# A change to a kernel

A Trainium2 kernel in raw Bass. Each change is traced through the code before it is run; then its result is given, and at the end why.

## The inputs

From the reference program:

~~~python
D_MODEL = 2048
BATCH = 1
SEQ = 128
DEPTH = 1
DEC_BATCH = 1
DEC_SEQ = 512
PAST_LEN = 256
GRID_W = 64
N_HEADS = 16
Q_LORA = 512
KV_LORA = 256
D_NOPE = 128
D_ROPE = 64
D_V = 128
ROPE_FREQS = D_ROPE // 4
ROPE_BASE = 10000.0
Q_BLOCK = 128
GM_WIDTH = 2048
GM_GROUPS = 8
GM_GC = GM_WIDTH // GM_GROUPS
CHUNK = 128
N_EXPERTS = 16
D_FF_EXPERT = D_MODEL // 2
EC_FACTOR = 2
IN_SPLITS = (Q_LORA, KV_LORA, D_ROPE, GM_WIDTH, GM_WIDTH, D_MODEL, D_MODEL)
IN_WIDTH = sum(IN_SPLITS)
EPS = 1e-6
kernel_name = "hybrid_mla_gmlp_ec_diffusion_step"
_drawn_inputs = setup_inputs
def setup_inputs(seed: int = 0) -> dict:
    key = jax.random.key(seed)
    ks = jax.random.split(key, 32)
    f = jnp.float32
    nrm = lambda k, shape, s: jax.random.normal(k, shape, f) * s
    L, D, H = DEPTH, D_MODEL, N_HEADS
    return {
        'x_prompt': nrm(ks[0], (BATCH, SEQ, D), 1.0),
        'x_sample': nrm(ks[1], (DEC_BATCH, DEC_SEQ, D), 1.0),
        'c': nrm(ks[2], (DEC_BATCH, D), 1.0),
        'cache_ckv': nrm(ks[3], (DEC_BATCH, L, PAST_LEN, KV_LORA), 1.0),
        'cache_krope': nrm(ks[4], (DEC_BATCH, L, PAST_LEN, D_ROPE), 1.0),
        'c_ctx': nrm(ks[5], (D,), 1.0),
        'g_attn': 1.0 + nrm(ks[6], (L, D), 0.02),
        'g_ffn': 1.0 + nrm(ks[7], (L, D), 0.02),
        'w_ada': nrm(ks[8], (L, D, 6 * D), 0.5 * D ** -0.5),
        'b_ada': nrm(ks[9], (L, 6 * D), 0.02),
        'w_in': nrm(ks[10], (L, D, IN_WIDTH), D ** -0.5),
        'g_qa': 1.0 + nrm(ks[11], (L, Q_LORA), 0.02),
        'w_qb': nrm(ks[12], (L, Q_LORA, H * (D_NOPE + D_ROPE)), Q_LORA ** -0.5),
        'g_kv': 1.0 + nrm(ks[13], (L, KV_LORA), 0.02),
        'w_uk': nrm(ks[14], (L, KV_LORA, H, D_NOPE), KV_LORA ** -0.5),
        'w_uv': nrm(ks[15], (L, KV_LORA, H, D_V), KV_LORA ** -0.5),
        'w_o_mla': nrm(ks[16], (L, H * D_V, D), (H * D_V) ** -0.5),
        'g_sgu': 1.0 + nrm(ks[17], (L, GM_WIDTH), 0.02),
        'w_s': nrm(ks[18], (L, GM_GROUPS, CHUNK, CHUNK), CHUNK ** -0.5),
        'b_s': 1.0 + nrm(ks[19], (L, GM_GROUPS, CHUNK), 0.02),
        'w_o_gm': nrm(ks[20], (L, GM_WIDTH, D), GM_WIDTH ** -0.5),
        'w_out': nrm(ks[21], (L, D, D), D ** -0.5),
        'w_router': nrm(ks[22], (L, D, N_EXPERTS), D ** -0.5),
        'w_e1': nrm(ks[23], (L, N_EXPERTS, D, D_FF_EXPERT), D ** -0.5),
        'w_e3': nrm(ks[24], (L, N_EXPERTS, D, D_FF_EXPERT), D ** -0.5),
        'w_e2': nrm(ks[25], (L, N_EXPERTS, D_FF_EXPERT, D), D_FF_EXPERT ** -0.5),
        'g_final': 1.0 + nrm(ks[26], (D,), 0.02),
    }
def setup_inputs(seed=0):
    import zlib
    import numpy as np
    out = dict(_drawn_inputs(seed))
    spreads = {}
    factors = {'cache_ckv': 8.0,
     'cache_krope': 8.0,
     'g_attn': 2.893,
     'g_ffn': 8.0,
     'g_qa': 8.0,
     'w_qb': 2.703,
     'g_kv': 2.708,
     'w_uk': 3.105,
     'g_sgu': 8.0,
     'b_s': 8.0,
     'g_final': 2.896}
    for name, (base, spread) in spreads.items():
        noise = np.random.default_rng([zlib.crc32(name.encode()), seed]).standard_normal(out[name].shape)
        drawn = base * np.exp(spread * noise) if base else spread * noise
        out[name] = __import__('jax').numpy.asarray(drawn.astype(out[name].dtype))
    for name, factor in factors.items():
        out[name] = (out[name] * factor).astype(out[name].dtype)
    return out
~~~

## The kernel

This version passes the check below. Parts that the changes do not touch are left out, as marked.

~~~python
from contextlib import ExitStack
import numpy as np
import concourse.bass as bass
from concourse import mybir
ALU = mybir.AluOpType
ACT = mybir.ActivationFunctionType
AX = mybir.AxisListType
F32 = mybir.dt.float32
F32R = mybir.dt.float32r
U32 = mybir.dt.uint32
P = 128
D = 2048
KT = D // P
N_CTX, N_LAT = 128, 512
N_TOK = N_CTX + N_LAT
TT = N_TOK // P
N_PAST = 256
Q_LORA, KV_LORA, D_ROPE = 512, 256, 64
HEADS, D_NOPE, D_V = 16, 128, 128
D_Q = D_NOPE + D_ROPE
ROPE_FREQS = D_ROPE // 4
# ... lines 22 to 24 left out
EXPERTS, D_FF = 16, D // 2
CAP_LAT, CAP_CTX = 2 * N_LAT // EXPERTS, 2 * N_CTX // EXPERTS
SLOTS = CAP_LAT + CAP_CTX
NC = 512
KG = 4
PIECE = KG * NC
# ... lines 31 to 34 left out
SM_SCALE = float(D_NOPE + D_ROPE) ** -0.5
# ... lines 36 to 41 left out
        self.hi, self.split, self.used = sem(f"{name}_hi"), sem(f"{name}_split"), sem(f"{name}_used")
        self.n_stage, self.n_w = n_stage, n_w
class Map:
    def __init__(self, nc, at):
        self.nc, self.at = nc, at
    def new(self, name, shape, dtype):
        size = 4 * int(np.prod(shape[1:]))
        t = self.nc.alloc_sbuf_tensor_at(name, list(shape), dtype, offset=self.at)
        self.at += (size + 31) // 32 * 32
        assert self.at <= SBUF_TO, (name, self.at)
        return t
def phase_semaphores(ctx, nc, M):
    made = []
    ctx.callback(lambda: M.finished.append(made))
    def sem(name):
        made.append(nc.alloc_semaphore(name))
        return made[-1]
# ... lines 59 to 72 left out
def product(pe, out, x_hi, x_lo, w_hi, w_lo, first, last):
    pe.matmul(out, x_hi, w_hi, start=first, stop=False)
    pe.matmul(out, x_hi, w_lo, start=False, stop=False)
    return pe.matmul(out, x_lo, w_hi, start=False, stop=last)
def pool_wait(pool, sem, value, passed):
    pool.wait_ge(sem, value)
    pool.sem_inc(passed, 1)
def x_tile(I, t):
    return I["x_prompt"][0] if t == 0 else I["x_sample"][0, bass.ts(t - 1, P), :]
def dense_piece(pe, st, n, g, wslot, W, x_hi, x_lo, acc, acc_ready, acc_free, evacuated, width=NC):
# ... lines 83 to 99 left out
def phase_front(nc, M, I, W, O):
    m = Map(nc, M.phase_at)
    hT_at = m.at
    M.hT_hi = m.new("hT_hi", [P, KT, N_TOK], F32R)
    M.hT_lo = m.new("hT_lo", [P, KT, N_TOK], F32R)
    M.hT_end = m.at
# ... lines 106 to 115 left out
    M.qk_at = m.at
# ... lines 117 to 132 left out
    M.qaT_hi, M.qaT_lo = (m.new(f"qaT_{h}", [P, KG, N_TOK], F32R) for h in ("hi", "lo"))
    m.at = kr_at
    M.krT_hi, M.krT_lo = (m.new(f"krT_{h}", [P, N_KEY], F32R) for h in ("hi", "lo"))
# ... lines 136 to 141 left out
    m.at = kr_at + 2 * 4 * N_KEY
# ... lines 143 to 149 left out
    shift = m.new("mod_shift", [P, KG, 2, 2, 2], F32)
    st = m.new("x_stats", [P, 4, TT], F32)
# ... lines 152 to 157 left out
    M.hw_raw = Map(nc, W.at).new("hw_raw", [P, 2, HW_ALL], F32)
    first = Map(nc, M.phase_at)
    M.ckvT = first.new("ckvT", [P, 2, N_KEY], F32)
    M.ckvT_hi, M.ckvT_lo = (first.new(f"ckvT_{h}", [P, 2, N_KEY], F32R) for h in ("hi", "lo"))
    M.hw_in, M.kv_full, M.kv_in = [M.pool_sem("hw_in0"), M.pool_sem("hw_in1")], M.pool_sem("kv_full_in"), M.pool_sem("kv_in")
    N_CH = 2 + 4 * D // NC
# ... lines 164 to 170 left out
    with ExitStack() as ctx:
        sem = phase_semaphores(ctx, nc, M)
# ... lines 173 to 178 left out
        x_sq, x_var, x_std, x_inv, x_hat, x_tr, ev_act, ev_dve = (
# ... lines 180 to 192 left out
        M.front_stored = [(st_sem[t], 16 * n_stores(N_CH)) for t in range(TT)] + [(mod_out, 64 * BLOCKS)]
# ... lines 194 to 356 left out
        def _(act):
# ... lines 358 to 364 left out
            def turned(t):
# ... lines 366 to 369 left out
            def rows(g):
# ... lines 371 to 462 left out
        def _(dve):
            def scaled(t):
# ... lines 465 to 470 left out
            def turned(t):
# ... lines 472 to 776 left out
def phase_heads(nc, M, I, W):
# ... lines 778 to 789 left out
    M.x_raw_at = M.phase_at + 4 * (2 * KT + KG) * N_TOK
    M.x_raw = Map(nc, M.x_raw_at).new("xT_raw", [P, 2, KG, N_TOK], F32)
    M.proj_w_in, M.proj_x_in = [M.pool_sem(f"proj_w_in{b}") for b in range(4)], [M.pool_sem(f"proj_x_in{b}") for b in range(2)]
# ... lines 793 to 804 left out
    with ExitStack() as ctx:
        sem = phase_semaphores(ctx, nc, M)
        pair = [ctx.enter_context(nc.psum_tensor(f"h_ps{b}", [P, 2, NC], F32)) for b in range(4)]
# ... lines 808 to 814 left out
        M.o_out = o_out
# ... lines 816 to 826 left out
        def own(n):
# ... lines 828 to 832 left out
        def cols(u):
# ... lines 834 to 857 left out
        def _(act):
# ... lines 859 to 878 left out
            def exp(a, u):
# ... lines 880 to 882 left out
                act.activation(prob[u % 2][:].rearrange("p (c n) -> p c n", c=2), lat_scores(u), ACT.Exp, bias=red[:, 1, cols(u)],
                               scale=SM_SCALE, accum_out=red[:, 2, cols(u)]).then_inc(exp_ok, 1)
# ... lines 885 to 933 left out
        def _(dve):
            lo = lambda out, src, hi: dve.tensor_tensor(out, src, hi.bitcast(F32), ALU.subtract)
# ... lines 936 to 1030 left out
        def _(pe):
# ... lines 1032 to 1074 left out
            def scores(a, u):
# ... lines 1076 to 1089 left out
                rows = bass.ts(u + 1, P)
# ... lines 1091 to 1141 left out
def phase_projects(nc, M, I, W):
    m = Map(nc, M.phase_at)
    x_hi, x_lo = (m.new(f"xT_{h}", [P, KT, N_TOK], F32R) for h in ("hi", "lo"))
# ... lines 1145 to 1149 left out
    turned = Map(nc, W.hi_at + 8 * PIECE).new("m_turned", [P, 2, KG, P], F32)
    rows = Map(nc, W.lo_at + 8 * PIECE)
# ... lines 1152 to 1155 left out
    ones = m.new("ones", [P, P], F32)
    M.shift_logit = m.new("shift_logit", [P, 2, EXPERTS], F32)
    M.squares = m.new("x_squares", [P, D // NC, TT], F32)
    M.logitT = m.new("logitT", [EXPERTS, N_TOK], F32)
    res_tmp, junk, xg_T, g_row = (more[:, t, :] for t in range(4))
    shift_w = junk.rearrange("p (k r e) -> p k r e", k=KT, r=2)
    first_xg = Map(nc, M.x_raw_at).new("xg_first", [P, 2, TT, NC], F32)
# ... lines 1163 to 1173 stand in the diff
    WT = {GM: I["w_o_gm"], MLA: I["w_o_mla"], OUT: I["w_out"]}
    PER = KG * N_CH
    N_PIECES = 3 * PER
    M.ew_landed = [M.pool_sem(f"ew_landed{n}") for n in range(8)]
    with ExitStack() as ctx:
        new = phase_semaphores(ctx, nc, M)
        sem = lambda n: new(f"proj_{n}")
        ps = [ctx.enter_context(nc.psum_tensor(f"p_ps{b}", [P, NC], F32)) for b in range(8)]
        w_in, w_h, w_split, w_used = M.proj_w_in, sem("w_hi"), sem("w_split"), sem("w_used")
        x_in, x_h, x_l = M.proj_x_in, sem("x_hi"), sem("x_lo")
        acc_ready, acc_free = sem("acc_ready"), sem("acc_free")
        side_in = [M.pool_sem(f"proj_side_in{t}") for t in range(TT)]
        gate_in, stored = M.pool_sem("proj_gate_in"), [M.pool_sem(f"proj_stored{t}") for t in range(TT)]
        turn_out = [M.pool_sem(f"proj_turn_out{b}") for b in range(2)]
        res, tr, tr_ev, first_h, first_l = sem("res"), sem("tr"), sem("tr_ev"), sem("first_hi"), sem("first_lo")
        w_r_in, shift_in, ones_ok = sem("w_router_in"), sem("shift2_in"), sem("ones_ok")
# ... lines 1190 to 1195 stand in the diff
        def chunk(s, i):
            return N_CH * s + i
# ... lines 1198 to 1246 left out
        def _(pool):
# ... lines 1248 to 1265 left out
            for c in range(3 * N_CH):
                s, i = c // N_CH, c % N_CH
                for t in range(TT):
                    pool.wait_ge(res, TT * c + t + 1)
                    if s == MLA and i < N_CH - 1:
                        n = TT * i + t
                        pool.wait_ge(tr_ev, n + 1)
                        pool.dma_start(M.mT.rearrange("(j p) n -> p j n", p=P)[:, i * KG:(i + 1) * KG, bass.ts(t, P)],
                                       turned[:, n % 2]).then_inc(turn_out[n % 2], 16)
                    elif s != MLA:
                        dst = M.ma if s == GM else M.xn
                        pool.dma_start(tile(dst, t, i), side[:, t, :]).then_inc(stored[t], 16)
# ... lines 1278 to 1281 left out
                if s == OUT and i < N_CH - 1:
                    load_gate(i + 1)
# ... lines 1284 to 1299 stand in the diff
                act.wait_ge(w_in[n % 4], 16 * (n // 4 + 1))
                if n >= 2:
# ... lines 1302 to 1304 left out
                act.activation(W.hi[:, n % 2, :], stage(n), ACT.Copy).then_inc(w_h, 1)
            def x_part(s, g):
                act.wait_ge(x_in[g % 2], 16 * (x_at(s, g) // 2 + 1))
                wait_free_group(act, s, g)
                act.activation(x_hi[:, KG * g:KG * g + KG, :], x_raw[:, g % 2], ACT.Copy).then_inc(x_h, 1)
# ... lines 1310 to 1346 left out
            for n in range(KG, N_PIECES):
# ... lines 1348 to 1359 left out
                if s == OUT and r == 2:
                    last_hi()
                if s == OUT and r > KG and r % KG == 1:
                    for t in range(TT):
                        square(r // KG - 1, t)
# ... lines 1365 to 1370 stand in the diff
        @block.vector
        def _(dve):
# ... lines 1373 to 1376 left out
            def x_part(s, g):
                dve.wait_ge(x_h, x_at(s, g))
                sub(x_lo[:, KG * g:KG * g + KG, :], x_raw[:, g % 2], x_hi[:, KG * g:KG * g + KG, :]).then_inc(x_l, 1)
# ... lines 1380 to 1478 left out
        def _(pe):
# ... lines 1480 to 1511 left out
            def turn_xg(i, t):
                n = TT * i + t
                pe.wait_ge(xg_ok, n + 1)
                if i < N_CH - 1:
                    if n:
                        pe.wait_ge(xg_ev, n)
                    out = ps[5]
                else:
                    out = ps[t]
                for j in range(KG):
                    ins = pe.transpose(out[:, bass.ts(j, P)], M.xg[i][t][:, j, :], M.ident[:])
                ins.then_inc(xg_tr, 1)
            def route(i, t):
                pe.wait_ge(xg_ev, TT * i + t + 1)
                if i and t < 2:
                    pe.wait_ge(logit_sum, 2 * i - 1 + t)
                if i == 0 and t < 2:
                    pe.wait_ge(shift_ok, 1)
                x = wide(xg_T) if i < N_CH - 1 else by_j(last_T, t)
                out = ps[7][0:EXPERTS, bass.ts(t - 1, P)] if t else ps[6][0:EXPERTS, 0:P]
                for j in range(KG):
                    ins = pe.matmul(out, w_r[:, KG * i + j, :], x[:, j, :], start=(j == 0), stop=(j == KG - 1))
                ins.then_inc(logit, 1)
# ... lines 1535 to 1540 left out
            for n in range(N_PIECES):
# ... lines 1542 to 1544 left out
                for t in range(TT):
# ... lines 1546 to 1548 left out
                    if i >= 0 and g == 2:
                        if t:
                            route(i, t - 1)
# ... lines 1552 to 1563 stand in the diff
    N0 = 2 * PB
# ... lines 1565 to 1576 stand in the diff
    hT_hi, hT_lo = (m.new(f"hiddenT_{h}", [P, HK, SLOTS], F32R) for h in ("hi", "lo"))
    y = m.new("expert_y", [SLOTS, D], F32)
    assert m.at <= M.phase_at + X_END
    m = Map(nc, M.phase_at + X_END + X_END // 4)
    more_stage = [m.new(f"w_stage{n}", [P, PIECE], F32) for n in range(4, 7)]
    m = Map(nc, M.x_raw_at)
# ... lines 1583 to 1587 left out
    rows = m.new("rows", [SLOTS, EXPERTS], U32)
# ... lines 1589 to 1591 left out
    st = m.new("r_stats", [P, 4, TT], F32)
    sm = m.new("r_softmax", [P, 4, TT], F32)
# ... lines 1594 to 1596 left out
    hT_raw = Map(nc, m.at).new("hiddenT_raw", [P, HK, SLOTS], F32)
    affT = m.new("r_affT", [EXPERTS, N_TOK], F32)
    val = m.new("r_val", [EXPERTS, SLOTS], F32)
    idx = m.new("r_idx", [EXPERTS, SLOTS], U32)
# ... lines 1601 to 1613 stand in the diff
    TXG = ((0, 6), (6, 12), (12, 16))
    with ExitStack() as ctx:
        sem = phase_semaphores(ctx, nc, M)
        pair = [ctx.enter_context(nc.psum_tensor(f"e_ps{b}", [P, 2, NC], F32)) for b in range(4)]
        s = Stream(sem, "ew", NS, NW, M.ew_landed)
        gathered, scattered = M.pool_sem("gathered"), M.pool_sem("scattered")
# ... lines 1620 to 1629 stand in the diff
        l_x, l_sq, l_sum, l_var, l_std, l_inv, l_ok, l_warm, l_half, l_raw = (sem(f"last_{n}") for n in ("x", "sq", "sum", "var", "std", "inv", "ok", "warm", "half", "raw"))
        clear_finished(nc, M)
# ... lines 1632 to 1635 left out
        def _(sp):
            def load(n, slot, src):
                load_piece(sp, s, n, slot, stage(slot), src)
            def first(e, n, j0):
                for which in range(2):
                    for q in range(PB):
                        load(n + PB * which + q, (j0 + PB * which + q) % NS, E13[which][e, q])
            def last(e, n, j0):
# ... lines 1644 to 1654 stand in the diff
                load(PB + q, q, E13[1][0, q])
            with sp.Fori(0, EXPERTS - 2) as i:
                first(i + 1, NP * i + N0, 0)
                last(i, NP * i + N0 + 2 * PB, 2 * PB)
            n0 = NP * (LAST - 1) + N0
            for q in range(PB):
                load(n0 + q, q, E13[0][LAST, q])
            sp.dma_start(g_final[:], I["g_final"].rearrange("(a n) -> a n", a=1).to_broadcast((P, D))).then_inc(g_in, 16)
            last(LAST - 1, n0 + PB, 0)
            for q in range(PB):
                load(n0 + 2 * PB + q, q, E13[1][LAST, q])
            last(LAST, n0 + 3 * PB, 0)
        @block.gpsimd
        def _(pool):
            pool.sem_inc(y_free, 1)
            pool.sem_inc(x_tr, 3)
# ... lines 1671 to 1679 stand in the diff
                pool_wait(pool, idx_s, 2 * e + 2, passed)
                pool_wait(pool, y_ev, 2 * e + 3, passed)
# ... lines 1682 to 1698 stand in the diff
            scatter(LAST - 1)
            def load_x(t):
                for h in range(2):
                    pool.dma_start(f_x[t % N_F][h][:], M.xn[bass.ts(t, P), bass.ts(h, D // 2)]).then_inc(f_in[t % N_F], 16)
            pool.tensor_copy(cur_s[:], rows[:, LAST:LAST + 1]).then_inc(idx_s, 1)
# ... lines 1704 to 1710 stand in the diff
                    pool_wait(pool, s.used, NW + NP * (LAST - 1) + N0 + 3 * PB, passed)
                if t == 4:
                    pool_wait(pool, h_tr, LAST + 2, passed)
                load_x(t)
            for t in range(TT):
                pool.wait_ge(f_ok, 2 * t + 2)
                dst = O["y_prompt"][0] if t == 0 else O["y_sample"][0, bass.ts(t - 1, P), :]
                for h in range(2):
                    pool.dma_start(dst[:, bass.ts(h, D // 2)], f_x[t][h][:]).then_inc(f_out[t], 16)
            pool.wait_ge(rows_y_ok, 2)
# ... lines 1721 to 1735 stand in the diff
                slot = j % NS
                uses = j // NS + 1 if i is None else N0 // NS + NP // NS * i + j // NS + 1
                w = j % NW if i is None else (N0 + j) % NW
                piece_hi(act, s, n, slot, uses, W.hi[:, w, :], stage(slot))
            def rows_hi(e, g):
                act.wait_ge(x_tr, 3 * e + g + 4)
                dst, src = turned_rows(e, g, True)
                act.activation(dst, src, ACT.Copy).then_inc(x_hi, 1)
            def silu(e):
                act.wait_ge(s.used, NW + PB if isinstance(e, int) and e == 0 else NW + N0 + NP * (e - 1) + PB)
# ... lines 1746 to 1750 left out
            def body(i, rows=True):
                n0 = NP * i + N0
                for j in range(NP):
                    hi(n0 + j + LEAD, j + LEAD, i)
                    if j == 7:
                        silu(i + 1)
                    if j == 8:
                        hidden_hi(i)
                    if j == 16 and rows:
                        rows_hi(i + 2, 0)
# ... lines 1761 to 1784 stand in the diff
            for j in range(N0):
# ... lines 1786 to 1793 stand in the diff
                act.wait_ge(h_tr, LAST + 1 + c)
                act.activation(hT_hi[:, c * HK // 2:(c + 1) * HK // 2, :], pair[3][:, c, 0:HK // 2 * SLOTS].rearrange("p (k n) -> p k n", n=SLOTS),
                               ACT.Copy).then_inc(h_hi, 1)
            def f_squares(t):
                act.wait_ge(f_in[t % N_F], 32 * (t // N_F + 1))
                for h in range(2):
                    if t + h:
                        act.wait_ge(f_sq, 2 * t + h)
                    else:
                        act.wait_ge(sil_ok, EXPERTS)
# ... lines 1804 to 1816 left out
            n0 = NP * (LAST - 1) + N0
# ... lines 1818 to 1842 left out
            act.activation(rst[:, 3:4], rst[:, 2:3], ACT.Sqrt).then_inc(l_std, 1)
        @block.vector
        def _(dve):
            dve.sem_inc(s.split, NS)
            sub = lambda out, src, part: dve.tensor_tensor(out, src, part.bitcast(F32), ALU.subtract)
            def lo(n, j, i):
                slot = j % NS
                w = j % NW if i is None else (N0 + j) % NW
                piece_lo(dve, s, n, W.lo[:, w, :], stage(slot), W.hi[:, w, :])
            def rows_lo(e, g):
# ... lines 1853 to 1858 stand in the diff
                dve.tensor_tensor(hid[:].rearrange("p (c n) -> p c n", c=2), pair[1][0:SLOTS, :, :],
                                  sil[:].rearrange("p (c n) -> p c n", c=2), ALU.mult).then_inc(hid_ok, 1)
# ... lines 1861 to 1864 left out
            def out(e, c, n_end):
                dve.wait_ge(s.used, NW + n_end)
# ... lines 1867 to 1870 left out
                dve.scalar_tensor_tensor(half(y), pair[2 + c][0:SLOTS, :, :], cur_gate[:], half(gate2), ALU.mult, ALU.mult).then_inc(y_ev, 1)
            def body(i, rows=True):
                n0 = NP * i + N0
                for j in range(NP):
# ... lines 1875 to 1880 stand in the diff
                        rows_lo(i + 2, 0)
                        rows_lo(i + 2, 1)
                    if j == 19:
                        out(i, 0, n0 + 2 * PB + 4)
                    if j == 20 and rows:
                        rows_lo(i + 2, 2)
                    if j == 23:
                        out(i, 1, n0 + 2 * PB + 8)
            half = lambda i: M.squares[:, 2 * i:2 * i + 2, :]
            dve.tensor_tensor(half(0), half(0), half(1), ALU.add).then_inc(sum2, 1)
            dve.wait_ge(sum2, 1)
            dve.tensor_tensor(st[:, 0, :], M.squares[:, 0, :], M.squares[:, 1, :], ALU.add).then_inc(sum2, 1)
            dve.wait_ge(sum2, 2)
            dve.tensor_scalar(st[:, 1, :], st[:, 0, :], 1.0 / D, EPS, ALU.mult, ALU.add).then_inc(var, 1)
            dve.wait_ge(std, 1)
            dve.reciprocal(st[:, 3, :], st[:, 2, :]).then_inc(inv, 1)
            dve.wait_ge(inv, 1)
            dve.wait_ge(log_tr, 1)
            for t in range(TT):
                dve.scalar_tensor_tensor(logits[:, t, :], pair[1][:, 0, bass.ts(t, EXPERTS)], st[:, 3, t:t + 1], M.shift_logit[:, min(t, 1), :],
                                         ALU.mult, ALU.add).then_inc(log_ok, 1)
            dve.wait_ge(log_ok, TT)
# ... lines 1903 to 1908 stand in the diff
                dve.wait_ge(ex_inv, t + 1)
                dve.tensor_scalar(aff[:, t, :], aff[:, t, :], sm[:, 3, t:t + 1], None, ALU.mult).then_inc(aff_ok, 1)
# ... lines 1911 to 1914 left out
            rounds = [(0, N_LAT, 8 * r) for r in range(CAP_LAT // 8)] + [(N_LAT, N_TOK, CAP_LAT + 8 * r) for r in range(CAP_CTX // 8)]
# ... lines 1916 to 1927 left out
            dve.tensor_scalar(idx_f[:, 0:CAP_LAT], idx_f[:, 0:CAP_LAT], float(N_CTX), None, ALU.add).then_inc(picks, 1)
            dve.wait_ge(pick_tr, 1)
            dve.tensor_copy(rows[:], pair[3][0:SLOTS, 0, EXPERTS:2 * EXPERTS]).then_inc(pick_ok, 1)
# ... lines 1931 to 1946 stand in the diff
                dve.wait_ge(f_sq, 2 * t + 2)
                dve.tensor_tensor(fst[:, 2, t:t + 1], fst[:, 0, t:t + 1], fst[:, 1, t:t + 1], ALU.add).then_inc(f_sum, 1)
                dve.wait_ge(f_sum, t + 1)
                dve.tensor_scalar(fst[:, 2, t:t + 1], fst[:, 2, t:t + 1], 1.0 / D, EPS, ALU.mult, ALU.add).then_inc(f_var, 1)
# ... lines 1951 to 1974 left out
            n0 = NP * (LAST - 1) + N0
# ... lines 1976 to 2002 left out
            dve.tensor_scalar(rst[:, 2:3], rst[:, 2:3], 1.0 / D, EPS, ALU.mult, ALU.add).then_inc(l_var, 1)
# ... lines 2004 to 2006 left out
            for h in range(2):
                c = bass.ts(h, D // 2)
                dve.scalar_tensor_tensor(xg[:, c], xg[:, c], rst[:, 4:5], g_final[0:SLOTS, c], ALU.mult, ALU.mult).then_inc(l_ok, 1)
        @block.tensor
        def _(pe):
# ... lines 2012 to 2019 stand in the diff
                    pe.wait_ge(x_lo, 3 * e + 1)
                a, b = TXG[g]
# ... lines 2022 to 2034 stand in the diff
                pe.wait_ge(y_ev, 2 * e + 1)
                for k in range(HK):
                    ins = pe.transpose(pair[3][:, k // (HK // 2), bass.ts(k % (HK // 2), SLOTS)], hid[:, bass.ts(k, P)], M.ident[0:SLOTS, 0:SLOTS])
                ins.then_inc(h_tr, 1)
            def last_up(n, w):
                pe.wait_ge(s.split, n + 1 + NS)
                for c in range(2):
                    for j in range(2):
                        k = KT - 2 + j
                        cols = slice(j * D_FF + c * NC, j * D_FF + (c + 1) * NC)
# ... lines 2045 to 2052 left out
            def down(e, n, c, q, w):
# ... lines 2054 to 2056 left out
                for j in range(2):
                    k = 2 * q + j
                    for cc in range(2):
                        cols = slice(j * D // 2 + cc * NC, j * D // 2 + (cc + 1) * NC)
                        ins = product(pe, pair[2 + c][0:SLOTS, cc, :], hT_hi[:, k, :], hT_lo[:, k, :], W.hi[:, w, cols], W.lo[:, w, cols], k == 0, k == HK - 1)
                ins.then_inc(s.used, 1)
            def down_plain(c, q, j):
                pe.wait_ge(s.landed[j % NS], 16 * (N0 // NS + NP // NS * (LAST - 1) + j // NS + 1))
                for jj in range(2):
                    k = 2 * q + jj
                    for cc in range(2):
# ... lines 2068 to 2082 stand in the diff
                        down(i, n0 + j, c, q, (N0 + j) % NW)
                        if j == 16 and rows:
                            turn_rows(i + 2, 0)
                            turn_rows(i + 2, 1)
                        if j == 20 and rows:
                            turn_rows(i + 2, 2)
# ... lines 2089 to 2091 left out
            for t in range(TT):
                pe.wait_ge(aff_ok, t + 1)
                out = pair[2][0:EXPERTS, 0, bass.ts(t - 1, P)] if t else pair[2][0:EXPERTS, 1, 0:P]
                pe.transpose(out, aff[:, t, :], M.ident[:]).then_inc(aff_tr, 1)
            pe.wait_ge(picks, 1)
            pe.transpose(pair[3][0:SLOTS, 0, 0:EXPERTS], val[:], M.ident[0:EXPERTS, 0:EXPERTS])
            pe.transpose(pair[3][0:SLOTS, 0, EXPERTS:2 * EXPERTS], idx_f[:], M.ident[0:EXPERTS, 0:EXPERTS])
# ... lines 2099 to 2112 stand in the diff
            pe.wait_ge(sil_ok, LAST)
            for q in range(PB):
                up(n0 + q, q, (N0 + q) % NW, pair[0])
# ... lines 2116 to 2138 left out
def rope_angles():
    t = np.arange(N_LAT)
    inv = 1.0 / (10000.0 ** (np.arange(ROPE_FREQS, dtype=np.float32) / ROPE_FREQS))
    inv = inv.astype(np.float32)
    return np.stack([(t // 64).astype(np.float32)[:, None] * inv, (t % 64).astype(np.float32)[:, None] * inv], 1)
def constants():
# ... lines 2145 to 2150 left out
    turned = np.roll(sin.reshape(N_TOK, 2, D_ROPE // 2), 1, 1).reshape(N_TOK, D_ROPE)
# ... lines 2152 to 2155 left out
def build(nc, I, O, phases=99):
    outer = ExitStack()
    M, W = Names(), Names()
    M.finished = []
    M.pool_sem = lambda name: outer.enter_context(nc.semaphore(name))
    keep = Map(nc, SBUF_FROM)
    M.ident = keep.new("ident", [P, P], F32)
    M.c_st = keep.new("c_st", [P, KT, 32], F32)
    W.at = keep.at
    W.stage = keep.new("w_stage", [P, 4, PIECE], F32)
    W.hi_at = keep.at
    W.hi = keep.new("w_hi", [P, 3, PIECE], F32R)
    W.lo_at = keep.at
    W.lo = keep.new("w_lo", [P, 3, PIECE], F32R)
    M.phase_at = keep.at
    dram = lambda name, shape: nc.dram_tensor(name, shape, F32, kind="Internal").ap()
    M.mod = dram("mod", [2, 6 * D])
    M.acts = dram("acts", [N_TOK, 4 * D])
    M.oaT = dram("oaT", [D, N_TOK])
# ... lines 2175 to 2181 stand in the diff
    M.kvT_hi_d, M.kvT_lo_d = (rounded(f"kvT_{h}_d", [P, 3, N_KEY]) for h in ("hi", "lo"))
    M.ckvT_d = dram("ckvT_d", [P, 2, N_TOK])
# ... lines 2184 to 2202 left out
def front_inputs(c, c_ctx, g_attn, w_ada, b_ada):
    w = w_ada[0].reshape(P, KT, 6 * D)
    first = w[:, :, 0:2 * D].reshape(P, A1, 2, 2, KG, 2, 2, P)
    first = first.transpose(4, 1, 0, 2, 3, 5, 6, 7).reshape(KG, A1, P, PIECE)
# ... lines 2207 to 2210 left out
    cols = np.concatenate([cs, by_tile(b[0:D]), by_tile(b[D:2 * D]), by_tile(g)], 1)
# ... lines 2212 to 2227 left out
def kernel(**inputs):
# ... lines 2229 to 2231 left out
    arrays, I, O = {}, {}, {}
    front = {n: np.asarray(inputs[n]) for n in ("c", "c_ctx", "g_attn", "w_ada", "b_ada")}
    mix = {n: np.asarray(inputs[n]) for n in ("cache_ckv", "cache_krope", "w_s", "b_s")}
    own = {n: np.asarray(inputs[n]) for n in ("w_qb", "w_uk", "w_uv")}
# ... lines 2236 to 2244 left out
        I[name] = nc.dram_tensor(f"in_{name}", a.shape, mybir.dt.from_np(a.dtype), kind="ExternalInput").ap()
# ... lines 2246 to 2250 left out
~~~

## The check

Each version is built for the chip and then run in the instruction-level simulator with its race detector on. The run must end, and the outputs must be finite and agree with the reference within bounds. A version can fail by a data race, a semaphore race, a deadlock, NaN or inf, wrong values, a read of memory that it has not written, or a refusal by the build. The simulator fills memory that was never written with NaN and refuses most reads of bytes that still belong to an earlier tile.

## Change 1, to the kernel above

~~~diff
--- before.py
+++ after.py
@@ -1163,11 +1163,11 @@
     third_xg = Map(nc, W.hi_at + 8 * PIECE).new("xg_third", [P, 4, NC], F32)
     wide = lambda t: t.rearrange("p (j n) -> p j n", j=KG)
     last_T = Map(nc, M.phase_at).new("xg_last_T", [P, KG, N_TOK], F32)
-    last_xg = Map(nc, M.phase_at + 4 * KT * N_TOK).new("xg_last", [P, KG, N_TOK], F32)
+    last_xg = Map(nc, M.phase_at + 4 * KT * N_TOK).new("xg_last", [P, TT, NC], F32)
     by_j = lambda x, t: x[:, :, bass.ts(t, P)]
     M.xg = [[wide(first_xg[:, i, t, :]) for t in range(TT)] for i in range(2)]
     M.xg.append([wide(third_xg[:, t, :] if t < 4 else more[:, t, :]) for t in range(TT)])
-    M.xg.append([by_j(last_xg, t) for t in range(TT)])
+    M.xg.append([wide(last_xg[:, t, :]) for t in range(TT)])
     N_CH = D // NC
     GM, MLA, OUT = range(3)
     XT = {GM: M.obT, MLA: M.oaT, OUT: M.mT}
@@ -1190,6 +1190,7 @@
         gain_in, gain_ok, xg_ok, sq_ok = M.pool_sem("proj_gain_in"), sem("gain2_ok"), sem("xg_ok"), sem("sq_ok")
         xg_tr, xg_ev, logit, logit_sum = sem("xg_tr"), sem("xg_ev"), sem("logit"), sem("logit_sum")
         shift_mul, shift_sum, shift_ok = sem("shift_mul"), sem("shift_sum"), sem("shift_ok")
+        M.xn_stored, M.h2_stored = stored, M.pool_sem("proj_h2_stored")
         clear_finished(nc, M)
         block = ctx.enter_context(nc.Block(no_gpsimd_drain=True))
         stage = lambda n: W.stage[:, n % 4, :]
@@ -1284,16 +1285,18 @@
                     pool.wait_ge(xg_ok, TT * i + TT)
                     load_gain(i + 1)
                 for t in range(TT):
-                    if s == OUT:
-                        pool.wait_ge(sq_ok, TT * i + t + 1)
                     if c + 1 < 3 * N_CH:
+                        if s == OUT:
+                            pool.wait_ge(sq_ok, TT * i + t + 1)
                         if s == MLA and i == 0:
                             pool.wait_ge(stored[t], 16 * N_CH)
                         if s != MLA:
                             pool.wait_ge(stored[t], 16 * (c + 1 if s == GM else c + 1 - N_CH))
                         load((c + 1) // N_CH, (c + 1) % N_CH, t)
-            for t in range(TT):
-                pool.wait_ge(stored[t], 16 * 2 * N_CH)
+                if s == OUT:
+                    for t in range(TT):
+                        pool.wait_ge(xg_ok, TT * i + t + 1)
+                        pool.dma_start(M.h2[bass.ts(t, P), bass.ts(i, NC)].rearrange("p (j n) -> p j n", j=KG), M.xg[i][t]).then_inc(M.h2_stored, 16)
         @block.scalar
         def _(act):
             def weights(n):
@@ -1365,6 +1368,7 @@
                 if s == OUT and r > KG and r % KG == 3:
                     for t in range(TT):
                         xg_turned(r // KG - 1, t)
+            act.activation(ones[:, 0:1], M.ident[:, 0:1], ACT.Sqrt)
             for t in range(TT):
                 square(N_CH - 1, t)
                 xg_turned(N_CH - 1, t)
@@ -1552,12 +1556,15 @@
                         turn_xg(i, t)
                     if i >= 0 and g == 3 and t == 0:
                         route(i, TT - 1)
+                    if n == N_PIECES - 1:
+                        if t >= 1:
+                            turn_xg(N_CH - 1, t - 1)
+                        if t >= 2:
+                            route(N_CH - 1, t - 2)
                 if c == chunk(OUT, 0) and g == 3:
                     sum_shift()
-            for t in range(TT):
-                turn_xg(N_CH - 1, t)
-                if t:
-                    route(N_CH - 1, t - 1)
+            turn_xg(N_CH - 1, TT - 1)
+            route(N_CH - 1, TT - 2)
             route(N_CH - 1, TT - 1)
 def phase_experts(nc, M, I, W, O):
     PB, NP = 8, 24
@@ -1565,12 +1572,11 @@
     LEAD, NS, NW = 3, 8, 3
     X_END = 4 * KT * N_TOK
     m = Map(nc, M.phase_at)
-    h_row = [m.new(f"h_row{b}", [P, D], F32) for b in range(3)]
-    shift = m.new("shift2_rows", [P, 2, D], F32)
-    assert m.at <= M.phase_at + X_END
-    m = Map(nc, M.phase_at)
-    xg = m.new("xg", [SLOTS, D], F32)
+    xg = m.new("xg", [SLOTS, D + 16], F32)
     xT_hi, xT_lo = (m.new(f"xgT_{h}", [P, KT, SLOTS], F32R) for h in ("hi", "lo"))
+    second = Map(nc, M.phase_at + X_END)
+    xT2_hi, xT2_lo = (second.new(f"xgT2_{h}", [P, KT, SLOTS], F32R) for h in ("hi", "lo"))
+    shift = Map(nc, M.x_raw_at + 4 * D).new("shift2_rows", [SLOTS, D], F32)
     sil = m.new("silu_a", [SLOTS, D_FF], F32)
     hid = m.new("hidden", [SLOTS, D_FF], F32)
     HK = D_FF // P
@@ -1601,13 +1607,14 @@
     idx_f = m.new("r_idx_f", [EXPERTS, SLOTS], F32)
     assert m.at <= M.phase_at + 2 * X_END + X_END // 4 * 3 + 4 * 4 * NC
     rows_lat, rows_ctx = m.new("rows_lat", [CAP_LAT, 1], U32), m.new("rows_ctx", [CAP_CTX, 1], U32)
+    inv_rows = m.new("r_inv_rows", [P, TT, 16], F32)
     fst, rst = m.new("f_stats", [P, 5, TT], F32), m.new("last_stats", [SLOTS, 5], F32)
     assert m.at <= M.phase_at + 2 * X_END + X_END // 4 * 3 + 6144
     g_final = Map(nc, M.phase_at + 2 * X_END + X_END // 4 * 3 + 6144).new("g_final_rows", [P, D], F32)
     f_x = [[Map(nc, M.phase_at + at).new(f"f_x{b}{h}", [P, D // 2], F32) for h, at in enumerate(ats)] for b, ats in enumerate((
         (X_END, X_END + 2 * D), (2 * X_END + X_END // 4 + 4 * D, 2 * X_END + X_END // 4 + 6 * D), (2 * X_END + X_END // 4 + 8 * D, X_END + X_END // 4 + 3 * 4 * PIECE)))]
-    f_x.append([Map(nc, M.phase_at + 4 * D + h * 4 * KT * SLOTS).new(f"f_x3{h}", [P, D // 2], F32) for h in range(2)])
-    f_x.append([Map(nc, M.phase_at + 4 * D + 2 * 4 * KT * SLOTS + h * 4 * D_FF).new(f"f_x4{h}", [P, D // 2], F32) for h in range(2)])
+    f_x.append([Map(nc, M.phase_at + 4 * (D + 16) + h * 4 * KT * SLOTS).new(f"f_x3{h}", [P, D // 2], F32) for h in range(2)])
+    f_x.append([Map(nc, M.phase_at + 4 * (D + 16) + 2 * 4 * KT * SLOTS + h * 4 * D_FF).new(f"f_x4{h}", [P, D // 2], F32) for h in range(2)])
     N_F = len(f_x)
     LAST = EXPERTS - 1
     stage = lambda slot: W.stage[:, slot, :] if slot < 4 else more_stage[slot - 4][:]
@@ -1620,10 +1627,11 @@
         idx_g, idx_s, passed, y_free, gate_in = sem("idx_g"), sem("idx_s"), sem("e_passed"), sem("y_free"), sem("gate2_in")
         x_tr, x_hi, x_lo, sil_ok, hid_ok, h_tr, h_hi, h_lo, y_ev = (
             sem(f"e_{n}") for n in ("x_tr", "x_hi", "x_lo", "sil_ok", "hid_ok", "h_tr", "h_hi", "h_lo", "y_ev"))
-        sum2, var, std, inv, scaled = (sem(f"r_{n}") for n in ("sum2", "var", "std", "inv", "scaled"))
+        sum2, var, std, inv, warm = (sem(f"r_{n}") for n in ("sum2", "var", "std", "inv", "warm"))
         log_tr, log_ok, top, neg, ex, ex_inv, aff_ok, aff_tr, aff_ev, picked, picks, pick_tr, pick_ok = (
             sem(f"r_{n}") for n in ("log_tr", "log_ok", "top", "neg", "ex", "ex_inv", "aff_ok", "aff_tr", "aff_ev", "picked", "picks", "pick_tr", "pick_ok"))
-        shift_in, h_ok, h_out = sem("r_shift_in"), sem("r_h_ok"), [M.pool_sem(f"r_h_out{b}") for b in range(3)]
+        shift_in, x_sc, inv_out = sem("r_shift_in"), sem("e_x_scaled"), M.pool_sem("r_inv_out")
+        all_rows = 16 * TT * (D // NC)
         f_in, f_out, g_in = [M.pool_sem(f"f_in{b}") for b in range(N_F)], [M.pool_sem(f"f_out{b}") for b in range(N_F)], sem("f_g_in")
         f_sq, f_sum, f_var, f_std, f_inv, f_ok, rows_y_ok, last_out = (
             *(sem(f"f_{n}") for n in ("sq", "sum", "var", "std", "inv", "ok", "rows")), M.pool_sem("last_out"))
@@ -1644,11 +1652,16 @@
                 for c in range(2):
                     for q in range(PB // 2):
                         load(n + 4 * c + q, (j0 + 4 * c + q) % NS, E2[e, c, q])
-            for r in range(2):
-                sp.dma_start(shift[:, r, :], M.mod[r:r + 1, 3 * D:4 * D].to_broadcast((P, D))).then_inc(shift_in, 16)
+            sp.wait_ge(inv, 2)
+            sp.dma_start(M.h2.rearrange("(t p) n -> p t n", p=P)[:, :, D:D + 16], inv_rows[:]).then_inc(inv_out, 16)
+            sp.wait_ge(M.h2_stored, all_rows // 2)
+            for a, b, r in ((0, CAP_LAT, 1), (CAP_LAT, SLOTS, 0)):
+                sp.dma_start(shift[a:b, :], M.mod[r:r + 1, 3 * D:4 * D].to_broadcast((b - a, D))).then_inc(shift_in, 16)
             for q in range(4, PB):
+                if q == PB - 1:
+                    for t in range(TT):
+                        sp.wait_ge(M.xn_stored[t], 16 * 2 * (D // NC))
                 load(q, q, E13[0][0, q])
-            sp.wait_ge(scaled, 4 * TT)
             for a, b, r in ((0, CAP_LAT, 1), (CAP_LAT, SLOTS, 0)):
                 sp.dma_start(gate2[a:b, :], M.mod[r:r + 1, 5 * D:6 * D].to_broadcast((b - a, D))).then_inc(gate_in, 16)
             for q in range(PB):
@@ -1671,9 +1684,13 @@
             def gather(e):
                 pool_wait(pool, x_tr, 3 * e + 3, passed)
                 pool.tensor_copy(cur_g[:], rows[:, bass.ds(e, 1)]).then_inc(idx_g, 1)
-                pool_wait(pool, idx_g, e + 1, passed)
+                pool_wait(pool, idx_g, e - 1, passed)
                 pool.indirect_dma_start(out=xg[:], out_offset=None, in_=M.h2,
                                         in_offset=bass.IndirectOffsetOnAxis(ap=cur_g[:, 0:1], axis=0)).then_inc(gathered, 16)
+            def gather_first(e):
+                pool_wait(pool, x_tr, 3 * e + 3, passed)
+                pool.indirect_dma_start(out=xg[:], out_offset=None, in_=M.h2,
+                                        in_offset=bass.IndirectOffsetOnAxis(ap=rows[:, e:e + 1], axis=0)).then_inc(gathered, 16)
             def scatter(e):
                 pool.tensor_copy(cur_s[:], rows[:, bass.ds(e, 1)]).then_inc(idx_s, 1)
                 pool.tensor_copy(cur_gate[:], gates[:, bass.ds(e, 1)]).then_inc(idx_s, 1)
@@ -1682,17 +1699,13 @@
                 pool.indirect_dma_start(out=M.xn, out_offset=bass.IndirectOffsetOnAxis(ap=cur_s[:, 0:1], axis=0),
                                         in_=y[:], in_offset=None, compute_op=ALU.add).then_inc(scattered, 16)
                 pool_wait(pool, scattered, 16 * e + 16, y_free)
-            pool.wait_ge(shift_in, 32)
+            pool.wait_ge(M.h2_stored, all_rows)
+            pool.wait_ge(inv_out, 16)
             for t in range(TT):
-                pool.wait_ge(scaled, 4 * t + 4)
-                pool.tensor_tensor(h_row[t % 3][:], h_row[t % 3][:], shift[:, min(t, 1), :], ALU.add).then_inc(h_ok, 1)
-                pool.wait_ge(h_ok, t + 1)
-                pool.dma_start(M.h2[bass.ts(t, P), :], h_row[t % 3][:]).then_inc(h_out[t % 3], 16)
-            for b in range(3):
-                pool.wait_ge(h_out[b], 32 if b < 2 else 16)
+                pool.wait_ge(M.xn_stored[t], 16 * 2 * (D // NC))
             pool.wait_ge(pick_ok, 2)
-            gather(0)
-            gather(1)
+            gather_first(0)
+            gather_first(1)
             with pool.Fori(0, EXPERTS - 2) as i:
                 gather(i + 2)
                 scatter(i)
@@ -1704,7 +1717,7 @@
             pool.tensor_copy(cur_gate[:], gates[:, LAST:LAST + 1]).then_inc(idx_s, 1)
             pool_wait(pool, idx_s, 2 * LAST + 2, passed)
             pool_wait(pool, x_tr, 3 * LAST + 6, passed)
-            pool.indirect_dma_start(out=xg[:], out_offset=None, in_=M.xn,
+            pool.indirect_dma_start(out=xg[:, 0:D], out_offset=None, in_=M.xn,
                                     in_offset=bass.IndirectOffsetOnAxis(ap=cur_s[:, 0:1], axis=0)).then_inc(gathered, 16)
             for t in range(TT):
                 if t == 3:
@@ -1721,15 +1734,16 @@
             pool.wait_ge(l_ok, 2)
             pool.wait_ge(f_out[0], 32)
             pool.indirect_dma_start(out=O["y_prompt"][0], out_offset=bass.IndirectOffsetOnAxis(ap=rows_ctx[:, 0:1], axis=0),
-                                    in_=xg[CAP_LAT:SLOTS, :], in_offset=None).then_inc(last_out, 16)
+                                    in_=xg[CAP_LAT:SLOTS, 0:D], in_offset=None).then_inc(last_out, 16)
             for t in range(1, TT):
                 pool.wait_ge(f_out[t], 32)
             pool.indirect_dma_start(out=O["y_sample"][0], out_offset=bass.IndirectOffsetOnAxis(ap=rows_lat[:, 0:1], axis=0),
-                                    in_=xg[0:CAP_LAT, :], in_offset=None).then_inc(last_out, 16)
+                                    in_=xg[0:CAP_LAT, 0:D], in_offset=None).then_inc(last_out, 16)
             pool.wait_ge(last_out, 32)
         def turned_rows(e, g, hi):
             a, b = TXG[g]
-            return (xT_hi if hi else xT_lo)[:, a:b, :], pair[0][:, g % 2, 0:(b - a) * SLOTS].rearrange("p (k n) -> p k n", n=SLOTS)
+            own = (xT2_hi, xT2_lo) if isinstance(e, int) and e == 1 else (xT_hi, xT_lo)
+            return own[0 if hi else 1][:, a:b, :], pair[0][:, g % 2, 0:(b - a) * SLOTS].rearrange("p (k n) -> p k n", n=SLOTS)
         @block.scalar
         def _(act):
             def hi(n, j, i):
@@ -1761,24 +1775,17 @@
                         rows_hi(i + 2, 1)
                     if j == 20 and rows:
                         rows_hi(i + 2, 2)
-            def scale_rows(t):
-                if t >= 3:
-                    act.wait_ge(h_out[t % 3], 16)
-                for i in range(4):
-                    act.activation(h_row[t % 3][:, bass.ts(i, NC)].rearrange("p (j n) -> p j n", j=KG), M.xg[i][t], ACT.Copy,
-                                   scale=st[:, 3, t:t + 1]).then_inc(scaled, 1)
             act.wait_ge(var, 1)
             act.activation(st[:, 2, :], st[:, 1, :], ACT.Sqrt).then_inc(std, 1)
-            act.wait_ge(inv, 1)
-            scale_rows(0)
+            act.activation(sm[:, 2, 0:1], M.ident[:, 0:1], ACT.Exp).then_inc(warm, 1)
+            act.wait_ge(warm, 1)
             act.wait_ge(neg, 1)
             for t in range(TT):
                 act.activation(aff[:, t, :], logits[:, t, :], ACT.Exp, bias=sm[:, 1, t:t + 1],
                                accum_out=sm[:, 2, t:t + 1]).then_inc(ex, 1)
-            for t in range(1, TT):
-                scale_rows(t)
-            act.wait_ge(scaled, 4 * TT)
             for j in range(LEAD):
+                if j == 2:
+                    act.wait_ge(M.h2_stored, all_rows // 4 * 3)
                 hi(j, j, None)
             for g in range(3):
                 rows_hi(0, g)
@@ -1786,8 +1793,11 @@
                 hi(j + LEAD, j + LEAD, None)
                 if j == 7:
                     silu(0)
-            for g in range(3):
-                rows_hi(1, g)
+                if j == PB + 2:
+                    rows_hi(1, 0)
+                    rows_hi(1, 1)
+                if j == PB + 5:
+                    rows_hi(1, 2)
             with act.Fori(0, EXPERTS - 2) as i:
                 body(i)
             def last_hidden_hi(c):
@@ -1853,6 +1863,11 @@
                 dve.wait_ge(x_hi, 3 * e + g + 1)
                 dst, src = turned_rows(e, g, False)
                 sub(dst, src, turned_rows(e, g, True)[0]).then_inc(x_lo, 1)
+            def rows_scaled(e, g):
+                if g == 0:
+                    dve.wait_ge(gathered, 16 * e + 16)
+                c = slice(TXG[g][0] * P, TXG[g][1] * P)
+                dve.scalar_tensor_tensor(xg[:, c], xg[:, c], xg[:, D:D + 1], shift[:, c], ALU.mult, ALU.add).then_inc(x_sc, 1)
             def hidden(e):
                 dve.wait_ge(s.used, NW + N0 if isinstance(e, int) and e == 0 else NW + N0 + NP * (e - 1) + 2 * PB)
                 dve.wait_ge(sil_ok, e + 1)
@@ -1875,6 +1890,8 @@
                     lo(n0 + j + LEAD, j + LEAD, i)
                     if j == 8:
                         hidden_lo(i)
+                    if j in (9, 10, 11) and rows:
+                        rows_scaled(i + 2, j - 9)
                     if j == 15:
                         hidden(i + 1)
                     if j == 16 and rows:
@@ -1903,6 +1920,7 @@
             dve.tensor_reduce(sm[:, 0, :], logits[:], AX.X, ALU.max).then_inc(top, 1)
             dve.wait_ge(top, 1)
             dve.tensor_scalar(sm[:, 1, :], sm[:, 0, :], -1.0, None, ALU.mult).then_inc(neg, 1)
+            dve.tensor_copy(inv_rows[:], st[:, 3, :].rearrange("p (t n) -> p t n", n=1).to_broadcast((P, TT, 16))).then_inc(inv, 1)
             for t in range(TT):
                 dve.wait_ge(ex, t + 1)
                 dve.reciprocal(sm[:, 3, t:t + 1], sm[:, 2, t:t + 1]).then_inc(ex_inv, 1)
@@ -1931,16 +1949,25 @@
             dve.tensor_copy(gates[:], pair[3][0:SLOTS, 0, 0:EXPERTS]).then_inc(pick_ok, 1)
             dve.tensor_scalar(rows_lat[:], pair[3][0:CAP_LAT, 0, 2 * EXPERTS - 1:2 * EXPERTS], -float(N_CTX), None, ALU.add).then_inc(rows_y_ok, 1)
             dve.tensor_copy(rows_ctx[:], pair[3][0:CAP_CTX, 0, 3 * EXPERTS - 1:3 * EXPERTS]).then_inc(rows_y_ok, 1)
-            for j in range(LEAD):
-                lo(j, j, None)
+            lo(0, 0, None)
+            lo(1, 1, None)
+            dve.wait_ge(shift_in, 32)
+            for g in range(3):
+                rows_scaled(0, g)
             for g in range(3):
                 rows_lo(0, g)
+            lo(2, 2, None)
             for j in range(N0):
                 lo(j + LEAD, j + LEAD, None)
+                if j in (4, 5, 6):
+                    rows_scaled(1, j - 4)
+                if j == PB + 2:
+                    rows_lo(1, 0)
+                    rows_lo(1, 1)
+                if j == PB + 5:
+                    rows_lo(1, 2)
             hidden(0)
             dve.wait_ge(gate_in, 32)
-            for g in range(3):
-                rows_lo(1, g)
             with dve.Fori(0, EXPERTS - 2) as i:
                 body(i)
             def f_variance(t):
@@ -2012,8 +2039,8 @@
             pe.sem_inc(s.used, NW)
             pe.sem_inc(y_ev, 1)
             def turn_rows(e, g):
+                pe.wait_ge(x_sc, 3 * e + g + 1)
                 if g == 0:
-                    pe.wait_ge(gathered, 16 * e + 16)
                     if not (isinstance(e, int) and e == 0):
                         pe.wait_ge(sil_ok, e)
                 if g == 2:
@@ -2022,13 +2049,13 @@
                 for k in range(a, b):
                     ins = pe.transpose(pair[0][:, g % 2, bass.ts(k - a, SLOTS)], xg[:, bass.ts(k, P)], M.ident[0:SLOTS, 0:SLOTS])
                 ins.then_inc(x_tr, 1)
-            def up(n, q, w, out):
+            def up(n, q, w, out, t_hi=xT_hi, t_lo=xT_lo):
                 pe.wait_ge(s.split, n + 1 + NS)
                 for j in range(2):
                     k = 2 * q + j
                     for c in range(2):
                         cols = slice(j * D_FF + c * NC, j * D_FF + (c + 1) * NC)
-                        ins = product(pe, out[0:SLOTS, c, :], xT_hi[:, k, :], xT_lo[:, k, :], W.hi[:, w, cols], W.lo[:, w, cols], k == 0, k == KT - 1)
+                        ins = product(pe, out[0:SLOTS, c, :], t_hi[:, k, :], t_lo[:, k, :], W.hi[:, w, cols], W.lo[:, w, cols], k == 0, k == KT - 1)
                 ins.then_inc(s.used, 1)
             def turn_hidden(e):
                 pe.wait_ge(hid_ok, e + 1)
@@ -2068,15 +2095,15 @@
                         cols = slice(jj * D // 2 + cc * NC, jj * D // 2 + (cc + 1) * NC)
                         ins = pe.matmul(pair[2 + c][0:SLOTS, cc, :], hT_raw[:, k, :], stage(j % NS)[:, cols], start=(k == 0), stop=(k == HK - 1))
                 ins.then_inc(s.used, 1)
-            def body(i, rows=True):
+            def body(i, turned=(xT_hi, xT_lo), rows=True):
                 n0 = NP * i + N0
                 pe.wait_ge(x_lo, 3 * i + 6)
                 pe.wait_ge(sil_ok, i + 1)
                 for q in range(PB):
-                    up(n0 + q, q, (N0 + q) % NW, pair[0])
+                    up(n0 + q, q, (N0 + q) % NW, pair[0], *turned)
                 turn_hidden(i)
                 for q in range(PB):
-                    up(n0 + PB + q, q, (N0 + PB + q) % NW, pair[1])
+                    up(n0 + PB + q, q, (N0 + PB + q) % NW, pair[1], *turned)
                 for c in range(2):
                     for q in range(PB // 2):
                         j = 2 * PB + 4 * c + q
@@ -2099,14 +2126,20 @@
             pe.transpose(pair[3][0:CAP_CTX, 0, 2 * EXPERTS:3 * EXPERTS], idx_f[:, CAP_LAT:SLOTS], M.ident[0:EXPERTS, 0:EXPERTS]).then_inc(pick_tr, 1)
             for g in range(3):
                 turn_rows(0, g)
-            pe.wait_ge(x_lo, 3)
             for q in range(PB):
+                for g in range(3):
+                    if TXG[g][0] == 2 * q:
+                        pe.wait_ge(x_lo, g + 1)
                 up(q, q, q % NW, pair[0])
             for q in range(PB):
                 up(PB + q, q, (PB + q) % NW, pair[1])
-            for g in range(3):
-                turn_rows(1, g)
-            with pe.Fori(0, EXPERTS - 2) as i:
+                if q == 2:
+                    turn_rows(1, 0)
+                    turn_rows(1, 1)
+                if q == 5:
+                    turn_rows(1, 2)
+            body(0, (xT2_hi, xT2_lo))
+            with pe.Fori(1, EXPERTS - 2) as i:
                 body(i)
             n0 = NP * (LAST - 1) + N0
             pe.wait_ge(x_lo, 3 * LAST + 3)
@@ -2175,7 +2208,7 @@
     M.ma = dram("ma", [N_TOK, D])
     M.mT = dram("mT", [D, N_TOK])
     M.xn = dram("xn", [N_TOK, D])
-    M.h2 = dram("h2", [N_TOK, D])
+    M.h2 = dram("h2", [N_TOK, D + 16])
     M.obT = dram("obT", [D, N_TOK])
     rounded = lambda name, shape: nc.dram_tensor(name, shape, F32R, kind="Internal").ap()
     M.qaT_hi_d, M.qaT_lo_d = (rounded(f"qaT_{h}_d", [TT, P, KG * P]) for h in ("hi", "lo"))
~~~

### Trace

**1. Hunks in order.**
- `last_xg` becomes `[P, TT, NC]`, 10240 bytes at phase_at + 40960. `M.xg[3]` is contiguous per t.
- `M.xn_stored` and `M.h2_stored` are new names.
- Projects pool: the final `stored` waits go; 20 stores of `M.xg[i][t]` into `M.h2` are added, all on one semaphore.
- ACT: a Sqrt warm-up into `ones`.
- PE: the last `turn_xg`/`route` calls move into the last piece.
- Experts layout: `h_row` goes; `xg` is `[80, 2064]`; `xT2_*` at X_END; `shift` at x_raw_at + 8192; `inv_rows` new; `f_x[3]`, `f_x[4]` shift.
- Semaphores: `scaled`, `h_ok`, `h_out` go; `warm`, `x_sc`, `inv_out` come.
- SP: store of `inv_rows`, wait on half of `h2_stored`, `shift` load, `xn_stored` waits.
- Pool: `gather` waits `e - 1`; `gather_first`; slices to D.
- `turned_rows` chooses `xT2` for e = 1.
- ACT/DVE: row scaling moves to DVE `rows_scaled`; expert 1 rows move into the N0 loop.
- PE: `turn_rows` waits `x_sc`; `up` takes operands; expert 0 waits `x_lo` by group; `body(0)` is peeled.
- `M.h2` widens to D + 16.

**2. Layout.** From phase_at: xg 4·2064 = 8256, xT pair 10240 gives 18496, sil and hid 8192 gives 26688, hT pair 5120 gives 31808, y 8192 gives 40000. The limit is 40960, so it fits. `xT2` takes 2·5120 = 10240, up to 51200, where `more_stage` begins. `f_x[3]` starts at 8256 and 13376, inside the xT pair; `f_x[4]` starts at 18496. `inv_rows` adds 320 bytes under the 6144 assert; the tiles before it are partly left out, so that total cannot be formed.

**3. Gather counts.** Only `gather(e)` with e ≥ 2 increments `idx_g`. At e = 2 the count is 1 = e − 1, and at e = 15 it is 14. `gather_first(1)` waits `x_tr` at 6, which is 3 from the initial increment plus three `turn_rows(0)`. So `xg` is free when the second gather lands. Counts agree.

**4. Scaling in place.** `rows_scaled(e, 0)` waits `gathered` at 16e+16, and PE waits `x_sc` at 3e+g+1. The factor `xg[:, D:D+1]` comes from `inv_rows` through h2; pool waits `inv_out` at 16 before gathering. SP waits `inv` at 2, met by the reciprocal and then the `inv_rows` copy. The [80,1] scalar and both tensors start at partition 0 in SBUF, a legal VectorE form.

**5. Does the half-count wait prove what it needs?** `sp.wait_ge(M.h2_stored, all_rows // 2)` waits for 160 of 320. Pool issues stores for i = 0..3 and never waits `h2_stored` in between. The stores of i = 0 and 1, which read `first_xg`, are complete before those of i = 2 are issued, since Pool waits `stored` for later stores of its queue; but those of i = 2 and 3 can be in flight together, and a count above 160 can include engine completions of i = 3 stores while an i = 2 store still reads. The Trainium skill's DMA page says two DMAs in flight on one semaphore can satisfy an intermediate value this way. ACT's wait at 240 before W.hi slot 2 (`third_xg`) has the same weakness. This is a real unordered access, though its visibility depends on how completions are modelled.

**6. Expert 1 rows in the N0 loop.** ACT at j = 7 does `hi(10)` and then `silu(0)`. PE after piece 10 runs `turn_rows(1, 0)`, needing `sil_ok` at 1 and `x_sc` at 4. DVE gives `x_sc` 4, 5, 6 at j = 4, 5, 6. ACT at j = 10 has `hi(13)` and then `rows_hi(1,0)` at `x_tr` 7. DVE at j = 10 gives `lo(13)` and `rows_lo(1,0)`. PE piece 13 needs only `lo(13)`, and `turn_rows(1,2)` needs `x_lo` at 4. No cycle. The steady `body(0)` still waits `x_lo` at 6 before it writes pair[0], and reads `xT2`, which the e = 1 calls wrote.

**7. Expert 0 start on PE.** Is PSUM pair[0] free when `up` begins?
`turn_rows(0, g)` transposes into `pair[0][:, g % 2, ...]`: g = 0 in half 0, g = 1 in half 1, g = 2 in half 0. Each half is [P, 512] fp32, one bank. For g = 2, PE waits `x_lo` at 1, so that g = 0 has been read.
The old line after these was `pe.wait_ge(x_lo, 3)`. Now at q = 0 only `TXG[0][0] == 0` matches, so PE waits `x_lo` at 1. That is already met. Then `up(0, 0, 0, pair[0])` writes `out[0:SLOTS, c, :]` for c = 0 and 1, both banks, with start at k == 0.

**8. Does another wait hold `up(0)` back?** Its own wait is `s.split` at n + 1 + NS = 9. DVE starts that semaphore at 8 and `lo(0, 0, None)` takes it to 9. DVE order is `lo(0)`, `lo(1)`, three `rows_scaled(0)`, three `rows_lo(0)`, `lo(2)`, so 9 is reached before any row is even scaled. W.hi and W.lo slot 0 are ready, and xT group 0 is ready. Nothing else stands before the matmul.
Meanwhile ACT runs `rows_hi(0, 1)` and `rows_hi(0, 2)`, which wait only `x_tr` at 5 and 6, and DVE runs `rows_lo(0, 1)` and `rows_lo(0, 2)`, which wait only `x_hi` at 2 and 3. They read banks 1 and 0 of pair[0].
Group 2's transposes finish immediately before `up(0)` on PE, so its readers come after `x_tr` = 6 while the matmul follows directly. No edge runs from these readers to the matmul. The later waits, `x_lo` at 2 for q = 3 and 3 for q = 6, protect the xT operands and come after pieces 0 to 2 have already written both banks.

**9. Consequence.** PE writes a bank × quadrant while ScalarE and VectorE read it; the PSUM page of the Trainium skill calls that a collision with wrong read data. The bytes overlap too: group 1 fills 480 columns of bank 1, group 2 320 columns of bank 0, and the matmul covers 512 columns on 80 of their 128 partitions. xT groups 1 and 2 may then hold partial sums rather than rows.

**10. Rest.** The last `turn_xg` calls use `ps[t]` for t = 0..3 during the final piece's loop and `ps[4]` after it; which banks that piece still accumulates into is in left-out lines, so this is not judged. The removed `sq_ok` waits in the last chunk guarded no load there.

**11. Weighing.** Step 5 is possible under some completion orders and may be reported as a semaphore race. Step 8 holds on every schedule, since no edge exists between the matmuls and the pending PSUM reads. The forecast is a data race on pair[0] at the start of expert 0, with wrong values behind it.

Verdict before the run: it fails with a data race (chance of passing: 4 in 100).

### Result

The version failed with a semaphore race.

~~~text
SemaphoreRace: Activation (I-17290) waits for semaphore $173 proj_h2_stored >= 240, which can be met by Pool (I-12490) (incremented it to 176), Pool (I-12492) (incremented it to 192), Pool (I-12494) (incremented it to 208), Pool (I-12496) (incremented it to 224), Pool (I-12498) (incremented it to 240) and also by Pool (I-12510) (incremented it to 256), Pool (I-12512) (incremented it to 272), Pool (I-12514) (incremented it to 288), Pool (I-12516) (incremented it to 304), Pool (I-12518) (incremented it to 320): on hardware the wait may pass after either.
~~~

## Trying a fix

Step 5 found this: `proj_h2_stored` at 240 should mean chunks 0 to 2, but chunk 3's increments, 256 to 320, can replace chunk 2's. Pool must order the chunks. Steps 7 and 8 name a second fault: `up(0)` needs `x_lo` at 3.

~~~diff
--- before.py
+++ after.py
@@ -1295,4 +1295,6 @@
                         load((c + 1) // N_CH, (c + 1) % N_CH, t)
                 if s == OUT:
+                    if i:
+                        pool.wait_ge(M.h2_stored, 16 * TT * i)
                     for t in range(TT):
                         pool.wait_ge(xg_ok, TT * i + t + 1)
@@ -2127,8 +2129,6 @@
             for g in range(3):
                 turn_rows(0, g)
+            pe.wait_ge(x_lo, 3)
             for q in range(PB):
-                for g in range(3):
-                    if TXG[g][0] == 2 * q:
-                        pe.wait_ge(x_lo, g + 1)
                 up(q, q, q % NW, pair[0])
             for q in range(PB):
~~~

Pool waits 80, 160 and 240 before the stores of chunks 1, 2 and 3. Every increment beyond SP's 160 or ACT's 240 then follows the counted ones. No semaphore is added, and Pool waits only for stores already issued. `x_lo` at 3 follows all readers of `pair[0]`; ACT and DVE reach it without `up(0)`, so no cycle appears. The remaining risk is overlapping space in left-out layout lines, now that the final `stored` waits are gone. Chance of passing: 80 in 100.

The patched version passed the check.

The run confirms that the patched version passes; it was not run on a chip. Ordering the chunks cures the partial wait at ACT. It gives up overlap between chunk 2's stores and chunk 3's. Of Pool's three waits only the one at 240 serves the partial wait; those before chunks 1 and 2 order more than the cure needs. `pe.wait_ge(x_lo, 3)` takes back expert 0's start by group. No run tested either hunk alone, so the need for the `pair[0]` wait rests on the code.

## Why change 1 failed

The rule is that a wait below the total of DMAs in flight on one semaphore, none of them ordered after another, names none of them. The message applies it, and the DMA page of the Trainium skill agrees. An uncounted increment is safe once it is ordered after the wait, or after the counted ones; Pool's new waits supply the second.

Before the change ACT read `M.xg` itself and waited `scaled` for `4 * TT` before `hi(j, j, None)`. On a chip an early pass could put split weights into `M.h2`; harm is possible, not run.

The trace in hindsight. Step 11 ranked wrongly. Step 5 had the reported wait, "ACT's wait at 240 before W.hi slot 2 (`third_xg`) has the same weakness", but said its visibility depends on how completions are modelled, and step 11 called it possible under some completion orders, allowed that it may be reported as a semaphore race, and still forecast the data race. The check reports that different increments can meet the wait, without a bad completion order having to occur.

The order was printed too: ACT reaches this wait at `j == 2`, before `rows_hi(0, g)`, one of the readers in step 8's bank race.

Step 8's missing edge stands in the printed code, but the failing run stopped on the semaphore and never reported that race. The patched version closes it together with the first fault, so its pass does not show what the check would have said of `pair[0]`.

To carry over. When several DMAs in flight share one semaphore and a new wait asks for less than their total, look for increments beyond the count that are ordered neither after the wait nor after the counted ones; here, at ACT's wait, those of five later stores were. If two faults are found, compare where each stands in an engine's program order before ranking them.
